# A change to a kernel

A Trainium2 kernel in Tile for eight cores. Each change is traced through the code before it is run; then its result is given, and at the end why.

## The inputs

From the reference program:

~~~python
D_MODEL = 1024
BATCH = 1
SEQ = 512
DEPTH = 2
DEC_BATCH = 1
DEC_SEQ = 256
PAST_LEN = 128
GRID_W = 64
N_EVEN = (DEPTH + 1) // 2
N_ODD = DEPTH // 2
S5_WIDTH = D_MODEL // 2
S5_GROUP = 16
S5_GROUPS = S5_WIDTH // S5_GROUP
S5_STATE = 64
DT_MIN = 1e-3
DT_MAX = 1e-1
NA_HEAD_DIM = 64
NA_HEADS = (D_MODEL // 2) // NA_HEAD_DIM
NA_WIDTH = NA_HEADS * NA_HEAD_DIM
NA_ROWS_MAX = 8
NA_COLS = 16
EVEN_IN = S5_WIDTH + 3 * NA_WIDTH
EVEN_MIX = S5_WIDTH + NA_WIDTH
GQA_HEAD_DIM = 64
GQA_HEADS = D_MODEL // GQA_HEAD_DIM
GQA_KV_HEADS = GQA_HEADS // 4
GQA_GROUP = GQA_HEADS // GQA_KV_HEADS
WINDOW = 128
BLOCK = 128
ODD_IN = (GQA_HEADS + 2 * GQA_KV_HEADS) * GQA_HEAD_DIM
ODD_MIX = GQA_HEADS * GQA_HEAD_DIM
T5_BUCKETS = 32
T5_MAX_DIST = 128
D_FF = 2816
RMS_EPS = 1e-6
NEG_INF = -1e30
kernel_name = 'hybrid_s5_natten_swa_encoder'
~~~

The reference program's inputs, by name, type and shape, before any split over the cores:

~~~text
x_prompt: bfloat16 [1, 512, 1024]
x_sample: bfloat16 [1, 256, 1024]
norm_ffn: bfloat16 [2, 2, 1024]
w_ffn_gate: bfloat16 [2, 2, 1024, 2816]
w_ffn_up: bfloat16 [2, 2, 1024, 2816]
w_ffn_down: bfloat16 [2, 2, 2816, 1024]
norm_mix: bfloat16 [2, 1024]
w_in_even: bfloat16 [1, 1024, 2048]
s5_lam_re: bfloat16 [1, 2, 32, 64]
s5_lam_im: bfloat16 [1, 2, 32, 64]
s5_log_dt: bfloat16 [1, 2, 32]
s5_b_re: bfloat16 [1, 2, 32, 64, 16]
s5_b_im: bfloat16 [1, 2, 32, 64, 16]
s5_c_re: bfloat16 [1, 2, 32, 16, 64]
s5_c_im: bfloat16 [1, 2, 32, 16, 64]
s5_d: bfloat16 [1, 512]
s5_w_glu: bfloat16 [1, 512, 512]
s5_b_glu: bfloat16 [1, 512]
na_rpb: bfloat16 [1, 8, 15, 31]
w_out_even: bfloat16 [1, 1024, 1024]
w_in_odd: bfloat16 [1, 1024, 1536]
gqa_sink: bfloat16 [1, 16]
w_out_odd: bfloat16 [1, 1024, 1024]
t5_table: bfloat16 [32, 16]
norm_final: bfloat16 [1024]
~~~

## The kernel

This version passes the check below. Parts that the changes do not touch are left out, as marked.

~~~python
import numpy as np
from concourse import mybir
import concourse.bass as bass
BF = mybir.dt.bfloat16
F16 = mybir.dt.float16
F32 = mybir.dt.float32
F32R = mybir.dt.float32r
I32 = mybir.dt.int32
AF = mybir.ActivationFunctionType
OP = mybir.AluOpType
AX = mybir.AxisListType
G8 = [list(range(8))]
D = 1024
FF = 2816
TOK = {"P": 64, "S": 32}
MAGIC = 12582912.0
ZW = 96
# ... lines 18 to 25 stand in the diff
        "s5_b_re": (None, None, a, None, None),
        "s5_b_im": (None, None, a, None, None),
        "s5_c_re": (None, None, a, None, None),
        "s5_c_im": (None, None, a, None, None),
        "s5_d": (None, a),
        "na_rpb": (None, a, None, None),
        "gqa_sink": (None, a),
        "t5_table": (None, a),
# ... lines 34 to 44 left out
def _consts():
# ... lines 46 to 50 left out
    for g in range(4):
        for ch in range(16):
            sel[g * 16 + ch, g, 112 + ch] = 1.0
    c["sel"] = sel
    sel2 = np.zeros((128, 8, 176), np.float16)
    for i in range(8):
        for ch in range(16):
            sel2[i * 16 + ch, i, 48 + ch] = 1.0
    c["sel2"] = sel2
    mp = np.full((128, 4, 32), -1e30, np.float32)
    for ct, ws in enumerate((0, 8, 24, 32)):
        for p in range(128):
            q = ct * 16 + p % 16
            st = min(max(q - 8, 0), 48)
            for j in range(32):
                if st <= ws + j < st + 16:
                    mp[p, ct, j] = 0.0
# ... lines 68 to 83 left out
    pw = np.zeros((128, 8, 9), np.float32)
    for q in range(9):
        pw[:, 0:4, q] = q
        pw[:, 4:8, q] = 8 - q
    bi = np.zeros((128, 64), np.float32)
    bi[:] = np.arange(64)
    sg = np.ones((128, 1), np.float32)
    sg[64:] = -1.0
    c["misc"] = np.concatenate([pw.reshape(128, 72), bi, sg], axis=1)
    c["mask"] = np.concatenate([mp.reshape(128, 128), ms.reshape(128, 96)], axis=1).astype(bf)
    return c
def kernel(tc, ins, outs):
    nc = tc.nc
    V, A, PE, SP = nc.vector, nc.scalar, nc.tensor, nc.sync
    consts = {k: nc.inline_tensor(v, name="cst_" + k) for k, v in _consts().items()}
    def mm(out, w, r, start, stop):
        PE.matmul(out, lhsT=w, rhs=r, start=start, stop=stop, skip_group_check=True)
    def bc(ap, shape):
        while ap.ndim < len(shape):
            ap = ap.unsqueeze(ap.ndim)
        return ap.to_broadcast(shape)
    import contextlib
    with contextlib.ExitStack() as es:
        cp = es.enter_context(tc.sbuf_pool(name="cp", bufs=1))
        wp = es.enter_context(tc.sbuf_pool(name="wp", bufs=1))
        ap_ = es.enter_context(tc.sbuf_pool(name="act", bufs=1))
        tp = es.enter_context(tc.sbuf_pool(name="tmp", bufs=2))
        pp = es.enter_context(tc.psum_pool(name="pp", bufs=1))
        ET = mybir.EngineType
        ALL = {ET.PE, ET.Activation, ET.DVE, ET.Pool, ET.SP}
        IO = {ET.Pool, ET.SP}
        cur = [None]
        def region(engines):
            if cur[0] is not None:
                cur[0].__exit__(None, None, None)
            cur[0] = None
            if engines:
                cur[0] = tc.manual_schedule(engines=engines)
                cur[0].__enter__()
# ... lines 123 to 148 stand in the diff
        def load_gu(idx):
            wg = wp.tile([128, 8, 384], BF, name="wg%d%d" % idx, tag="wg", bufs=1)
            wu = wp.tile([128, 8, 384], BF, name="wu%d%d" % idx, tag="wu", bufs=1)
            SP.dma_start(out=wg[:], in_=wslice("w_ffn_gate", idx))
            SP.dma_start(out=wu[:], in_=wslice("w_ffn_up", idx))
            return wg, wu
        gd_ = nc.dram_tensor("gated", [64], BF, kind="Internal")
        gcnt = [0]
        def gate(t):
            g = gcnt[0] % 64
# ... lines 159 to 175 stand in the diff
        ztp = su.tile([128, 8, 208], BF, name="ztp")
        zts = su.tile([128, 4, 192], BF, name="zts")
        V.memset(ztp[:], 0.0)
        V.memset(zts[:], 0.0)
        ldt = su.tile([128, 8], BF, name="ldt")
        PL.dma_start(out=ldt[:], in_=ins["s5_log_dt"][0].rearrange("d g -> (d g)").partition_broadcast(128))
        for k, key in enumerate(("s5_lam_re", "s5_lam_im")):
            PL.dma_start(out=rows[60 + 8 * k:68 + 8 * k, :].rearrange("g (h p) -> g h p", h=2), in_=ins[key][0].rearrange("d g p -> (d g) p").unsqueeze(1).to_broadcast([8, 2, 64]))
        PL.dma_start(out=rows[56:60, :].rearrange("g (j c) -> g j c", j=8), in_=ins["s5_d"][0, :].rearrange("(g c) -> g c", g=4).unsqueeze(1).to_broadcast([4, 8, 16]))
        misc = cp.tile([128, 137], F32, name="misc")
        PL.dma_start(out=misc[:], in_=consts["misc"][:, :])
# ... lines 187 to 200 stand in the diff
        mks = mk[:, 128:224].rearrange("p (a b) -> p a b", a=2)
        onehb = cp.tile([33, 512], BF, name="onehb")
        t5 = cp.tile([32, 2], BF, name="t5")
        bG = cp.tile([128, 2, 386], BF, name="bG")
        zpd = nc.dram_tensor("zpd", [128, 8 * 208], BF, kind="Internal")
        zsd = nc.dram_tensor("zsd", [128, 4 * 192], BF, kind="Internal")
        def mid_loads():
            SP.dma_start(out=bl[0:64, 0], in_=ins["s5_b_re"][0].rearrange("d g p c -> p (d g) c"))
            SP.dma_start(out=bl[64:128, 0], in_=ins["s5_b_im"][0].rearrange("d g p c -> p (d g) c"))
            SP.dma_start(out=bl[0:64, 1], in_=ins["s5_b_im"][0].rearrange("d g p c -> p (d g) c"))
            SP.dma_start(out=bl[64:128, 1], in_=ins["s5_b_re"][0].rearrange("d g p c -> p (d g) c"))
            SP.dma_start(out=crow[:, 0, :], in_=ins["s5_c_re"][0].rearrange("d g c p -> (d g c) p"))
            SP.dma_start(out=crow[:, 1, :], in_=ins["s5_c_im"][0].rearrange("d g c p -> (d g c) p"))
            SP.dma_start(out=onehb[:], in_=consts["oneh"][:, :])
            SP.dma_start(out=t5[:], in_=ins["t5_table"][:, :])
            SP.dma_start(out=mk[:], in_=consts["mask"][:, :])
            for t, c0 in enumerate((512, 1024, 0, 1536)):
                SP.dma_start(out=wie[:, :, t * 64:(t + 1) * 64], in_=ins["w_in_even"][0, :, bass.ds(pid * 64 + c0, 64)].rearrange("(k p) f -> p k f", p=128))
        def late_loads():
            for r in range(4):
                PL.dma_start(out=zts[32 * r:32 * r + 32, :, 128 - 32 * r:159 - 32 * r], in_=ins["na_rpb"][0, 0, 7 - r:11 - r, :].partition_broadcast(32))
            for c in (0, 385):
                PL.dma_start(out=bG[:, :, c], in_=ins["gqa_sink"][0, :].partition_broadcast(128), allow_slow_non_contiguous=True)
            PL.dma_start(out=sel[:], in_=consts["sel"][:, :, :])
# ... lines 225 to 249 stand in the diff
                inc = cc.remote_dma_broadcast_einops(out, inp, remote_sem=recv, **kw)
                cc.wait_inc(recv, inc, acquire=[out])
        def norm_a(s, ci, name, dt=F32):
            T = TOK[s]
            x = X[s]
            sq = tp.tile([128, 8, T], BF, name="sq" + name, tag="sq" + s, bufs=1)
            A.activation(sq[:], x[:], AF.Square)
            xg = tp.tile([128, 8, T], dt, name="xg" + name, tag="xg" + s, bufs=1)
            V.tensor_tensor(xg[:], x[:], bc(cols[:, ci * 8:ci * 8 + 8], [128, 8, T]), OP.mult)
            return sq, xg
        def norm_b(s, sx, dt, name):
            T = TOK[s]
            sq, xg = sx
            ss = psB("ss" + name, (128, T))
            for k in range(8):
                mm(ss[:], ones[:], sq[:, k, :], k == 0, k == 7)
            y = rsq(ss, [128, T], s, name)
            hn = tp.tile([128, 8, T], dt, name="hn" + name, tag="hn" + s, bufs=1)
            for h in range(2):
                V.tensor_tensor(hn[:, 4 * h:4 * h + 4], xg[:, 4 * h:4 * h + 4], y[:].unsqueeze(1).to_broadcast([128, 4, T]), OP.mult)
            return hn
        def rsq(ss, shape, s, name):
            ms = tp.tile(shape, F32, name="ms" + name, tag="ms" + s, bufs=1)
            y = tp.tile(shape, F32, name="y" + name, tag="y" + s, bufs=1)
            a = tp.tile(shape, F32, name="a" + name, tag="a" + s, bufs=1)
            V.tensor_scalar(ms[:], ss[:], 1.0 / D, 1e-6, OP.mult, OP.add)
            V.tensor_scalar(y[:].bitcast(I32), ms[:].bitcast(I32), -0.5, float(0x5f3759df), OP.mult, OP.add)
            for _ in range(2):
                V.scalar_tensor_tensor(a[:], y[:], -0.5, y[:], OP.mult, OP.mult)
                V.tensor_tensor(a[:], a[:], ms[:], OP.mult)
                V.scalar_tensor_tensor(y[:], a[:], 1.5, y[:], OP.add, OP.mult)
            return y
        def norm_ag(s, sx, dt, name):
            T = TOK[s]
            hn = norm_b(s, sx, dt, name)
            out = []
            for h in range(2):
                e_ = ap_.tile([128, 8, 4 * T], dt, name="ev%s%d" % (name, h), tag="ev%s%d" % (s, h), bufs=1)
                collective(s, e_[:], hn[:, 4 * h:4 * h + 4].rearrange("p k t -> p (k t)"), st=(0 if s == "P" else 1) + 2 * h, repeat="R p f -> S p R f")
                out.append(e_[:].rearrange("p r (k t) -> p r k t", k=4))
            return [out[k // 4][:, :, k % 4, :] for k in range(8)]
        def gu_tile(s, ev, wg, wu, send, t, nm):
            T = TOK[s]
            N = 8 * T
            if True:
                g = psA("g" + nm + str(t), (128, N))
                u = psA("u" + nm + str(t), (128, N))
                for ps, w in ((g, wg), (u, wu)):
                    for k in range(8):
                        mm(ps[:], w[:, k, :], ev[k], k == 0, k == 7)
                th = tp.tile([128, N], F32, name="th" + nm + str(t), tag="th" + s)
                A.activation(th[:], g[:], AF.Tanh, scale=0.5)
                V.scalar_tensor_tensor(th[:], th[:], 1.0, g[:], OP.add, OP.mult)
                V.scalar_tensor_tensor(send[:, :, t, :], th[:].rearrange("p (r t) -> p r t", r=8), 0.125, u[:].rearrange("p (r t) -> p r t", r=8), OP.mult, OP.mult)
        def gu_new(s, nm):
            return ap_.tile([128, 8, 3, TOK[s]], F16, name="send" + nm, tag="snd" + s, bufs=1)
        def gu_x(s, send, nm):
            T = TOK[s]
            hr = ap_.tile([128, 8, 3 * T], F16, name="hr" + nm, tag="hr" + s, bufs=1)
            collective(s, hr[:], send[:].rearrange("p r t f -> p r (t f)"), rearrange="R p S f -> S p R f")
            return hr[:].rearrange("p r (t f) -> p r t f", t=3)
        def gate_up(s, ev, wg, wu, nm):
            flush()
            send = gu_new(s, nm)
            for t in range(3):
                gu_tile(s, ev, wg[:, :, t * 128:(t + 1) * 128], wu[:, :, t * 128:(t + 1) * 128], send, t, nm)
            return gu_x(s, send, nm)
        def down_mm(s, acc, hr, wd, k0, k1):
            for kk in range(k0, k1):
                r, t = (kk // 3, kk % 3) if kk < 21 else (7, 2)
                for m in range(8):
                    mm(acc[:, m, :], wd[kk // 2][:, kk % 2, m * 128:(m + 1) * 128], hr[:, r, t, :], kk == 0 and m == 0, kk == 21)
        def wout_mm(s, acc, mix, w, r0, r1):
            for r in range(r0, r1):
                for m in range(8):
                    mm(acc[:, m, :], w[r // 4][:, r % 4, m * 128:(m + 1) * 128], mix[:, r, :], r == 0 and m == 0, r == 7)
        def finish(mmf, n, src, w, scale, ci, dt, nm, mid=None):
            acc = {s: psacc("acc" + nm + s, (128, 8, TOK[s])) for s in "SP"}
            sx = {}
            def upd(s):
                V.scalar_tensor_tensor(X[s][:], acc[s][:], scale, X[s][:], OP.mult, OP.add)
                sx[s] = norm_a(s, ci, nm + s, F32 if dt is not None else BF)
            mmf("S", acc["S"], src["S"], w, 0, n)
            upd("S")
            mmf("P", acc["P"], src["P"], w, 0, n // 2)
            if dt is not None:
                ev["S"] = norm_ag("S", sx["S"], dt, nm + "S")
            else:
                mid("S", sx["S"])
            mmf("P", acc["P"], src["P"], w, n // 2, n)
            upd("P")
            def rest():
                ev["P"] = norm_ag("P", sx["P"], dt, nm + "P")
            if dt is not None:
                pend.append(rest)
            else:
                mid("P", sx["P"])
        pend = []
# ... lines 348 to 367 stand in the diff
            keep = {"bpad", "dg", "trig", "decP", "decS", "PT1", "PT2", "Q1", "Q2", "M0"}
            def small(name, shape=(128, 8), dt=F32):
                return (cp if name in keep else su).tile(list(shape), dt, name=name)
            dtt = small("dtt")
            A.activation(dtt[:], ldt[:], AF.Exp)
            lr, li = small("lr"), small("li")
            V.tensor_tensor(lr[:], lre, dtt[:], OP.mult)
            V.tensor_tensor(li[:], lim, dtt[:], OP.mult)
            f = small("f")
            V.tensor_scalar(f[:], li[:], 1.0 / (2 * np.pi), 0.0, OP.mult, OP.add)
            NPH = 72 + 72 + 8 + 512 + 512
# ... lines 379 to 398 stand in the diff
            SINT = trig[:, 152:664].rearrange("p (a b) -> p a b", a=8)
            COST = trig[:, 664:1176].rearrange("p (a b) -> p a b", a=8)
            yield
            mag = small("mag", (128, 8, 9))
            V.tensor_tensor(mag[:], bc(lr[:], [128, 8, 9]), pw, OP.mult)
            A.activation(mag[:], mag[:], AF.Exp)
            tnh = small("tnh")
            A.activation(tnh[:], lr[:], AF.Tanh, scale=0.5)
            ar, ai = small("ar", (128, 8, 9)), small("ai", (128, 8, 9))
            V.tensor_tensor(ar[:], mag[:], cosq.rearrange("p (a b) -> p a b", a=8), OP.mult)
            V.tensor_tensor(ai[:], mag[:], sinq.rearrange("p (a b) -> p a b", a=8), OP.mult)
            decP = small("decP", (128, 8, 64))
            decS = small("decS", (128, 8, 32))
            DEC = {"P": decP, "S": decS}
# ... lines 413 to 420 stand in the diff
                V.tensor_copy(a1i[:, h:h + 4], ai[:, h:h + 4, q])
                V.tensor_copy(cs1[:, h:h + 4], cosq.rearrange("p (a b) -> p a b", a=8)[:, h:h + 4, q])
            e1, e2, nr = small("e1"), small("e2"), small("nr")
            V.tensor_scalar(e1[:], tnh[:], -1.0, 1.0, OP.mult, OP.add)
            V.reciprocal(e1[:], e1[:])
            V.scalar_tensor_tensor(e1[:], tnh[:], 2.0, e1[:], OP.mult, OP.mult)
            V.tensor_tensor(nr[:], e1[:], cs1[:], OP.mult)
            V.scalar_tensor_tensor(e2[:], sinh_, -2.0, sinh_, OP.mult, OP.mult)
            V.tensor_tensor(nr[:], nr[:], e2[:], OP.add)
            den, crr, cii, tt1 = small("den"), small("crr"), small("cii"), small("tt1")
            V.tensor_tensor(den[:], lre, lre, OP.mult)
            V.tensor_tensor(tt1[:], lim, lim, OP.mult)
            V.tensor_tensor(den[:], den[:], tt1[:], OP.add)
# ... lines 434 to 436 left out
            V.tensor_tensor(crr[:], crr[:], tt1[:], OP.add)
# ... lines 438 to 440 left out
            V.tensor_tensor(cii[:], cii[:], tt1[:], OP.subtract)
            V.scalar_tensor_tensor(cii[:], cii[:], 256.0, den[:], OP.mult, OP.mult)
            yield
            B1, B2 = bl[:, 0], small("B2", (128, 8, 16))
            V.tensor_scalar(B2[:], bl[:, 1], sgn, -1.0, OP.mult, OP.mult)
            bb1, bb2, tb = small("bb1", (128, 8, 16)), small("bb2", (128, 8, 16)), small("tb", (128, 8, 16))
            cb, cib = bc(crr[:], [128, 8, 16]), bc(cii[:], [128, 8, 16])
            V.tensor_tensor(bb1[:], B1, cb, OP.mult)
            V.tensor_tensor(tb[:], B2[:], cib, OP.mult)
            V.tensor_tensor(bb1[:], bb1[:], tb[:], OP.add)
            V.tensor_tensor(bb2[:], B2[:], cb, OP.mult)
            V.tensor_tensor(tb[:], B1, cib, OP.mult)
# ... lines 453 to 471 stand in the diff
            pw_ = psB("ptw", (128, 8, 128), F16)
            for gd in range(8):
                PE.transpose(pw_[:, gd, :], Wp[:, gd].rearrange("p a b -> p (a b)"), identh[:])
            A.copy(PT1[:], pw_[:])
            V.tensor_copy(PT2[:, :, 0:64], pw_[:, :, 64:128])
            V.tensor_scalar(PT2[:, :, 64:128], pw_[:, :, 0:64], -1.0, 0.0, OP.mult, OP.add)
            yield
            crow2 = small("crow2", (128, 128), BF)
            V.tensor_copy(crow2[:, 0:64], crow[:, 1, :])
            V.tensor_copy(crow2[:, 64:128], crow[:, 0, :])
            ptc = psB("ptc", (128, 2, 128), BF)
            PE.transpose(ptc[:, 0, :], crow[:].rearrange("p a b -> p (a b)"), identb[:])
            PE.transpose(ptc[:, 1, :], crow2[:], identb[:])
            C1 = small("C1", (128, 8, 16))
            C2 = small("C2", (128, 8, 16))
            V.tensor_scalar(C1[:].rearrange("p a b -> p (a b)"), ptc[:, 0, :], sgn, 1.0, OP.mult, OP.mult)
            V.tensor_scalar(C2[:].rearrange("p a b -> p (a b)"), ptc[:, 1, :], -1.0, 0.0, OP.mult, OP.add)
            Q1 = small("Q1", (128, 8, 9, 16), F16)
            Q2 = small("Q2", (128, 8, 9, 16), F16)
            for h in (0, 4):
                sh = [128, 4, 9, 16]
# ... lines 493 to 500 stand in the diff
                QE.tensor_tensor(qa[:], c2v, arv, OP.mult)
                QE.tensor_tensor(qb[:], c1v, aiv, OP.mult)
                QE.tensor_tensor(Q2[:, h:h + 4], qa[:], qb[:], OP.subtract)
            yield
            M0 = small("M0", (128, 4, 128), F16)
            dg = small("dg", (128, 4, 128))
            for g in range(4):
                PL.tensor_scalar(dg[:, g], identb[:], dcol[:, g:g + 1], 1.0, OP.mult, OP.mult)
            def build_m0():
                m0p = psB("m0p", (128, 4, 128))
                for g in range(4):
                    for j in range(8):
                        mm(m0p[:, g, 16 * j:128], bpad[:, g, 112 - 16 * j:240 - 16 * j], Q1[:, g, 0:8 - j].rearrange("p a b -> p (a b)"), j == 0, False)
                    for j in range(8):
                        mm(m0p[:, g, 0:16 * (j + 1)], bpad[:, 4 + g, 112 - 16 * j:240 - 16 * j], Q1[:, 4 + g, 8 - j:9].rearrange("p a b -> p (a b)"), False, j == 7)
                V.scalar_tensor_tensor(M0[:], m0p[:], 1.0 / 256, dg[:], OP.mult, OP.add)
            C5["build_m0"] = build_m0
# ... lines 518 to 524 stand in the diff
            C5.update(SINT=SINT, COST=COST, DEC=DEC, PT1=PT1, PT2=PT2, Q1=Q1, Q2=Q2, M0=M0, bP=bP, bS=bS)
        gen = s5_setup()
# ... lines 527 to 553 stand in the diff
            (V.tensor_copy if c == 0 else A.copy)(wie32[:, :, 128 * c:128 * c + 128], wie[:, :, 128 * c:128 * c + 128])
        for _ in gen:
            pass
        finish(down_mm, 22, hr, wd, 2.0, 4, F32R, "m0")
        flush()
        region({ET.PE, ET.Pool, ET.SP})
        SINT, COST, DEC, PT1, PT2, Q1, Q2, M0, bP, bS = (C5[k] for k in ("SINT", "COST", "DEC", "PT1", "PT2", "Q1", "Q2", "M0", "bP", "bS"))
        su_cm.__exit__(None, None, None)
        mp_cm = tc.sbuf_pool(name="mp", bufs=1)
        mp = mp_cm.__enter__()
        bgh = C5["bgh"]
        def even_proj(s, ev):
            T = TOK[s]
            N = 8 * T
            p0 = psA("ep0" + s, (128, N))
            p1 = psA("ep1" + s, (128, N))
            for h in range(2):
                for ps, c in ((p1, 128), (p0, 0)):
                    for k in range(4 * h, 4 * h + 4):
                        mm(ps[:], wie32[:, k, c:c + 128], ev[k], k == 0, k == 7)
# ... lines 574 to 580 left out
            A.mul(q[:].rearrange("p (t r c) -> p t r c", t=nt, r=nr_), p0[0:64, :].rearrange("p (r t c) -> p t r c", t=nt, r=nr_), 0.125)
            V.tensor_copy(k_[:], p0[64:128, :])
            A.copy(v[:], p1[64:128, :])
            return q, k_, u, v
        S5 = {s: {} for s in "PS"}
        def s5_sel(s, u):
            T = TOK[s]
            U = S5[s]["U"] = mp.tile([128, 2, 4, T], F16, name="U" + s)
            up = psA("Up" + s, (128, 4, T))
            for g in range(4):
                for j in range(8):
                    mm(up[:, g, :], sel[:, g, 112 - 16 * j:240 - 16 * j], u[:, j, :], g == 0 and j == 0, j == 7)
            A.copy(U[:, 0], up[:])
            V.tensor_copy(U[:, 1], up[:, :, ::-1])
        def s5_v(s):
            T = TOK[s]
            U = S5[s]["U"]
            v1 = psA("V1" + s, (128, 8, T))
            v2 = psA("V2" + s, (128, 8, T))
# ... lines 600 to 662 left out
        def na_score(s, p):
            nt, kw, wss, bias = NAP[s]
            q, k_, _, _ = pr[s]
# ... lines 666 to 681 left out
        def na_vt(s):
            nt, kw, wss, bias = NAP[s]
            _, _, _, v = pr[s]
# ... lines 685 to 738 left out
        SP.dma_start(out=wglu[:], in_=ins["s5_w_glu"][0].rearrange("(r p) f -> p r f", p=128))
        woe = [wp.tile([128, 4, D], BF, name="woe%d" % h, tag="big", bufs=2) for h in range(2)]
# ... lines 741 to 743 left out
        wd = load_d((0, 1), ev["P"])
# ... lines 745 to 768 left out
        woo = [wp.tile([128, 4, D], BF, name="woo%d" % h, tag="big", bufs=2) for h in range(2)]
        def load_odd():
            gate(ev["P"][7][0:1, 0, 0:1])
            for t, src in enumerate((pid * 128, 1024 + (pid // 2) * 64, 1280 + (pid // 2) * 64)):
                w = 128 if t == 0 else 64
                o = (0, 128, 192)[t]
                SP.dma_start(out=wio[:, :, o:o + w], in_=ins["w_in_odd"][0, :, bass.ds(src, w)].rearrange("(k p) f -> p k f", p=128))
        pend.append(load_odd)
        def gqa_bias():
            t5b = ap_.tile([33, 2, 128], BF, name="t5b")
            V.memset(t5b[:], 1.0)
            V.tensor_copy(t5b[0:32], bc(t5[:], [32, 2, 128]))
            tvd = nc.dram_tensor("tvd", [2, 128, 512], BF, kind="Internal")
            for h in range(2):
                tv = psB("tv%d" % h, (128, 512))
                mm(tv[:], t5b[:, h], onehb[:], True, True)
                tvs = ap_.tile([128, 512], BF, name="tvs%d" % h, tag="tvs")
                A.copy(tvs[:], tv[:])
                nc.gpsimd.dma_start(out=tvd[h], in_=tvs[:])
                nc.gpsimd.dma_start(out=bG[:, h, 1:385], in_=bass.AP(tvd, h * 65536 + 128, [[511, 128], [1, 384]]))
        def ffn(idx, gu, wd, ci, nxt, final_out=None, lw=True, mid=None):
            nm = "%d%d" % idx
            gun = None
            for s in "SP":
                hr[s] = gate_up(s, ev[s], gu[0], gu[1], nm + s)
                if s == "S" and mid is not None:
                    mid()
            if nxt is not None:
                gun = load_gu(nxt)
            finish(down_mm, 22, hr, wd, 2.0, ci, F16 if nxt is not None else None, "d" + nm, final_out)
            wdn = []
            if nxt is not None and lw:
                pend.append(lambda: wdn.extend(load_d(nxt, ev["P"])))
            return gun, wdn
        wd10, wd11 = [], []
        pend.append(lambda: load_d((1, 0), ev["P"], wb, wd10, 0, 8))
        gu10, _ = ffn((0, 1), gu01, wd, 2, (1, 0), lw=False, mid=gqa_bias)
        pend.append(lambda: load_d((1, 0), ev["P"], wb, wd10, 8, 11))
        pend.append(lambda: load_d((1, 1), ev["P"], None, wd11, 0, 5))
        gu11, _ = ffn((1, 0), gu10, wd10, 5, (1, 1), lw=False)
        wb_cm.__exit__(None, None, None)
        mp_cm = tc.sbuf_pool(name="mp2", bufs=1)
        mp = mp_cm.__enter__()
        wd = wd11
        def load_woo():
            gate(ev["P"][7][0:1, 0, 0:1])
            for rr in range(2):
# ... lines 816 to 823 stand in the diff
            T = TOK[s]
            N = 8 * T
            p0 = psA("op0" + s, (128, N))
            p1 = psA("op1" + s, (128, N))
            for h in range(2):
                for ps, c in ((p1, 128), (p0, 0)):
                    for k in range(4 * h, 4 * h + 4):
                        mm(ps[:], wio[:, k, c:c + 128], ev[k], k == 0, k == 7)
# ... lines 832 to 835 left out
            A.copy(k_[64:128, :], p1[0:64, :])
            A.mul(q[:], p0[:], 0.125)
            V.tensor_copy(v[:], p1[64:128, :])
            return q, k_, v
        def odd_vt(s):
            nb = TOK[s] // 16
            v = pr[s][2]
            vt = psB("ovt" + s, (128, nb, 64), F16)
            vts = VT[s] = mp.tile([128, nb, 64], F16, name="ovts" + s)
            for b in range(nb):
                PE.transpose(vt[:, b, :], v[:, b * 128:(b + 1) * 128], identh[0:64, 0:64])
            A.copy(vts[:], vt[:])
        GQ = {}
        VT = {}
        osd = {s: mp.tile([128, 8, TOK[s]], F16, name="osd" + s) for s in "SP"}
        def geo(s, n):
            nb = TOK[s] // 16
            b0, b1 = max(0, n - 1), min(nb, n + 2)
            c0 = 129 if n == 0 else 0
            c1 = 257 if n == nb - 1 else (386 if n == 0 else 385)
            return nb, b0, b1, c0, c1, 1 + (b0 - n + 1) * 128, (b1 - b0) * 128
        def g_score(s, n, h):
            nb, b0, b1, c0, c1, kc0, nk = geo(s, n)
            q, k_, _ = pr[s]
            nm = "g%s%d%d" % (s, n, h)
            hs = slice(64 * h, 64 * h + 64)
            sc = psA("sc" + nm, (128, 386))
            mm(sc[:, c0:c1], identb[:], bG[:, h, c0:c1], True, False)
            mm(sc[:, kc0:kc0 + nk], q[hs, n * 128:(n + 1) * 128], k_[hs, b0 * 128:b1 * 128], False, True)
            mx = mp.tile([128, 1], F32, name="mx" + nm, tag="mx", bufs=3)
            V.tensor_reduce(mx[:], sc[:, c0:c1], AX.X, OP.max, negate=True)
            pe = GQ[s, n, h] = mp.tile([128, 386], F16, name="pe" + nm, tag="pe", bufs=4)
# ... lines 868 to 871 left out
        def g_rest(s, n):
            nb, b0, b1, c0, c1, kc0, nk = geo(s, n)
# ... lines 874 to 926 left out
        def final_out(s, sx):
            i, T = "PS".index(s), TOK[s]
            sq, xg = sx
            pt = psB("fo" + s, (T, 8, 128), BF)
            for k in range(8):
                PE.transpose(pt[:, k, :], xg[:, k, :], identb[:])
            ss = psB("ssf" + s, (T, 1))
# ... lines 934 to 947 left out
~~~

## The check

Each version is built for the chip and then run in the instruction-level simulator with its race detector on. The run must end, and the outputs must be finite and agree with the reference within bounds. A version can fail by a data race, a semaphore race, a deadlock, NaN or inf, wrong values, a read of memory that it has not written, or a refusal by the build. The simulator fills memory that was never written with NaN and refuses most reads of bytes that still belong to an earlier tile. Tile gives a tile its slot at its first write; tiles of one tag take their slots in the order in which the code first writes them, while other ready work may be reordered; a deadlock over slots is found when the kernel is built.

## Change 1, to the kernel above

~~~diff
--- before.py
+++ after.py
@@ -18,8 +18,6 @@
 def input_shard_spec():
     a = ("core_a", "core_b", "hbm")
     return {
-        "x_prompt": (None, a, None),
-        "x_sample": (None, a, None),
         "s5_lam_re": (None, None, a, None),
         "s5_lam_im": (None, None, a, None),
         "s5_log_dt": (None, None, a),
@@ -123,26 +121,23 @@
         region(ALL)
         su_cm = tc.sbuf_pool(name="su", bufs=1)
         su = su_cm.__enter__()
-        def dump(name, t):
-            pass
         def psA(name, shape=(128, 512), dt=F32):
             return pp.tile(list(shape), dt, name=name, tag="A", bufs=4)
         def psacc(name, shape, dt=F32):
             return pp.tile(list(shape), dt, name=name, tag="acc", bufs=2)
         def psB(name, shape, dt=F32):
             return pp.tile(list(shape), dt, name=name, tag="B", bufs=2)
+        xa = {}
+        xa["S"] = [su.tile([128, 2, D], BF, name="xaS", tag="xaS")]
+        SP.dma_start(out=xa["S"][0][:], in_=ins["x_sample"][0].rearrange("(b p) d -> p b d", p=128))
         pid = SP.partition_id()
-        xr = {}
-        for s, key in (("P", "x_prompt"), ("S", "x_sample")):
-            xr[s] = su.tile([TOK[s], D], BF, name="xr" + s)
-            SP.dma_start(out=xr[s][:], in_=ins[key][0, :, :])
         identb = cp.tile([128, 128], BF, name="identb")
         A.dma_start(out=identb[:], in_=consts["ident"][:, :])
         rows = su.tile([80, 128], BF, name="rows")
         A.dma_start(out=rows[0:32, :], in_=ins["norm_ffn"][:, :, :].rearrange("a b (k p) -> (a b k) p", p=128))
-        SP.dma_start(out=rows[32:48, :], in_=ins["norm_mix"][:, :].rearrange("a (k p) -> (a k) p", p=128))
+        A.dma_start(out=rows[32:48, :], in_=ins["norm_mix"][:, :].rearrange("a (k p) -> (a k) p", p=128))
+        A.dma_start(out=rows[48:56, :], in_=ins["norm_final"][:].rearrange("(k p) -> k p", p=128))
         A.dma_start(out=rows[76:80, :], in_=ins["s5_b_glu"][0].rearrange("(k p) -> k p", p=128))
-        SP.dma_start(out=rows[48:56, :], in_=ins["norm_final"][:].rearrange("(k p) -> k p", p=128))
         def wslice(key, idx):
             off = (pid * 384 - (pid // 7) * 256).with_bounds(min_val=0, max_val=2432)
             return ins[key][idx[0], idx[1], :, bass.ds(off, 384)].rearrange("(k p) f -> p k f", p=128)
@@ -159,17 +154,26 @@
             gcnt[0] += 1
             v = t.bitcast(BF) if t.dtype != BF else t
             SP.dma_start(out=gd_[g:g + 1].unsqueeze(0), in_=v[0:1, 0:1])
-        def load_d(idx, first, pool=None, ch=None, lo=0, hi=11):
+        def load_d(idx, first, pool=None, ch=None, lo=0, hi=11, lag=2):
             ch = [] if ch is None else ch
-            gate(first[7][0:1, 0, 0:1])
+            if first is not None:
+                gate(first[7][0:1, 0, 0:1])
             for c in range(lo, hi):
-                if c >= lo + 2:
-                    gate(ch[c - 2][0:1, 0, 0:1])
+                if c >= lo + lag:
+                    gate(ch[c - lag][0:1, 0, 0:1])
                 t = (pool or wp).tile([128, 2, D], BF, name="wd%d%d_%d" % (idx[0], idx[1], c), tag="wd", bufs=11)
                 SP.dma_start(out=t[:], in_=ins["w_ffn_down"][idx[0], idx[1], c * 256:(c + 1) * 256, :].rearrange("(k p) f -> p k f", p=128))
                 ch.append(t)
             return ch
         gu00 = load_gu((0, 0))
+        xa["P"] = []
+        for h in range(2):
+            xa["P"].append(su.tile([128, 2, D], BF, name="xaP%d" % h, tag="xaP%d" % h))
+            SP.dma_start(out=xa["P"][h][:], in_=ins["x_prompt"][0, 256 * h:256 * h + 256, :].rearrange("(b p) d -> p b d", p=128))
+        xr = su.tile([96, D], BF, name="xr")
+        for o, (s, key) in ((0, ("P", "x_prompt")), (64, ("S", "x_sample"))):
+            T = TOK[s]
+            SP.dma_start(out=xr[o:o + T, :], in_=ins[key][0, bass.ds(pid * T, T), :])
         PL = nc.gpsimd
         ones = cp.tile([128, 128], BF, name="ones")
         V.memset(ones[:], 1.0)
@@ -187,14 +191,14 @@
         pw = misc[:, 0:72].rearrange("p (a b) -> p a b", a=8)
         bidx = misc[:, 72:136]
         sgn = misc[:, 136:137]
-        for r in range(8):
+        def ztp_loads():
+          for r in range(8):
             PL.dma_start(out=ztp[16 * r:16 * r + 16, :, 144 - 16 * r:175 - 16 * r], in_=ins["na_rpb"][0, 0, 7 - r:15 - r, :].partition_broadcast(16))
         crow = su.tile([128, 2, 64], BF, name="crow")
         bl = su.tile([128, 2, 8, 16], BF, name="bl")
         sel = cp.tile([64, 4, 240], F16, name="sel")
         sel2 = cp.tile([128, 8, 176], F16, name="sel2")
         wie = wp.tile([128, 8, 256], BF, name="wie", tag="wi")
-        bpz = su.tile([128, 4, 8, 32], BF, name="bpz")
         bsz = su.tile([128, 2, 4, 48], BF, name="bsz")
         mk = su.tile([128, 224], BF, name="mk")
         mkp = mk[:, 0:128].rearrange("p (a b) -> p a b", a=4)
@@ -225,25 +229,21 @@
             PL.dma_start(out=sel2[:], in_=consts["sel2"][:, :, :])
             PL.dma_start(out=zpd[:, :], in_=ztp[:].rearrange("p a b -> p (a b)"))
             PL.dma_start(out=zsd[:, :], in_=zts[:].rearrange("p a b -> p (a b)"))
+        def later_loads():
+            bpz = C5["bpz"] = su.tile([128, 4, 8, 32], BF, name="bpz", tag="rbc")
             for ct, ws in enumerate((0, 8, 24, 32)):
                 PL.dma_start(out=bpz[:, ct], in_=bass.AP(zpd, 159 + ws - 16 * ct, [[8 * 208 - 1, 128], [208, 8], [1, 32]]))
             for qt, ws in enumerate((0, 16)):
                 PL.dma_start(out=bsz[:, qt], in_=bass.AP(zsd, 143 + ws - 32 * qt, [[4 * 192 - 1, 128], [192, 4], [1, 48]]))
         identh = cp.tile([128, 128], F16, name="identh")
         X = {}
-        def xstart(s):
-            T = TOK[s]
-            X[s] = ap_.tile([128, 8, T], F32, name="X" + s)
-            pt = psB("xt" + s, (128, 8, T), BF)
+        def xstart():
+            pt = psB("xt", (128, 8, 96), BF)
             for k in range(8):
-                PE.transpose(pt[:, k, :], xr[s][:, k * 128:(k + 1) * 128], identb[0:T, 0:T])
-            V.tensor_copy(X[s][:], pt[:])
-        xstart("S")
-        cols = cp.tile([128, 56], F32, name="cols")
-        pt = psA("rowsT", (128, 56), BF)
-        PE.transpose(pt[:], rows[0:56, :], identb[0:56, 0:56])
-        V.tensor_copy(cols[:], pt[:])
-        xstart("P")
+                PE.transpose(pt[:, k, :], xr[:, k * 128:(k + 1) * 128], identb[0:96, 0:96])
+            for o, s in ((0, "P"), (64, "S")):
+                X[s] = ap_.tile([128, 8, TOK[s]], F32, name="X" + s)
+                V.tensor_copy(X[s][:], pt[:, :, o:o + TOK[s]])
         def collective(s, out, inp, st=None, **kw):
             with tc.collective(replica_groups=G8, shared_outs=[out], sems=1, stream=st if st is not None else (0 if s == "P" else 1)) as cc:
                 (recv,) = cc.sems
@@ -348,20 +348,56 @@
         def flush():
             while pend:
                 pend.pop(0)()
-        ev = {}
         V.tensor_copy(identh[:], identb[:])
-        sx0 = {s: norm_a(s, 0, "n0" + s) for s in "SP"}
-        for s in "SP":
-            ev[s] = norm_ag(s, sx0[s], F32R, "n0" + s)
-        late_loads()
-        mid_loads()
-        wd = load_d((0, 0), ev["P"])
+        cols = cp.tile([128, 56], F32, name="cols")
+        cols2 = cp.tile([128, 24], F32, name="cols2")
+        pt = psB("rowsT", (128, 80), BF)
+        PE.transpose(pt[:], rows[:, :], identb[0:80, 0:80])
+        V.tensor_copy(cols[:], pt[:, 0:56])
+        V.tensor_copy(cols2[:], pt[:, 56:80])
+        ones32 = su.tile([128, 128], F32R, name="ones32")
+        V.tensor_copy(ones32[:], ones[:])
+        evt = {s: [ap_.tile([128, 4, 8 * TOK[s]], F32R, name="ev0%s%d" % (s, h), tag="ev%s%d" % (s, h), bufs=1) for h in range(2)] for s in "SP"}
+        ev = {s: [evt[s][k // 4][:, k % 4, :] for k in range(8)] for s in "SP"}
+        xts, rbc = {"S": [], "P": []}, {}
+        def x_tr(s, j):
+            nb = TOK[s] // 16
+            nk = 4 if s == "S" else 2
+            t = psacc("xt%s%d" % (s, j), (128, nk, 8 * TOK[s]), BF)
+            for kk in range(nk):
+                k = j * nk + kk
+                for b in range(nb):
+                    PE.transpose(t[:, kk, b * 128:(b + 1) * 128], xa[s][b // 2][:, b % 2, k * 128:(k + 1) * 128], identb[:])
+            xts[s].append(t)
+        def x_rstd(s):
+            nb = TOK[s] // 16
+            ss = su.tile([128, nb], F32, name="ss0" + s)
+            for b in range(nb):
+                if b % 2 == 0:
+                    ja = su.tile([128, D], BF, name="ja%s%d" % (s, b), tag="ja")
+                    A.activation(ja[:], xa[s][b // 2][:, b % 2, :], AF.Square, accum_out=ss[:, b:b + 1])
+                else:
+                    jv = su.tile([128, D], BF, name="jv%s%d" % (s, b), tag="jv")
+                    V.scalar_tensor_tensor(jv[:], xa[s][b // 2][:, b % 2, :], 1.0, xa[s][b // 2][:, b % 2, :], OP.mult, OP.mult, accum_out=ss[:, b:b + 1])
+            y = rsq(ss, [128, nb], s, "0" + s)
+            dgr = su.tile([128, nb, 128], F32R, name="dgr" + s, tag="dgr")
+            for b in range(nb):
+                V.tensor_scalar(dgr[:, b], identb[:], y[:, b:b + 1], 1.0, OP.mult, OP.mult)
+            return dgr
+        def x_bc(s, dgr):
+            nb = TOK[s] // 16
+            rb = psB("rb" + s, (128, 8 * TOK[s]))
+            for b in range(nb):
+                mm(rb[:, b * 128:(b + 1) * 128], ones32[:], dgr[:, b], b == 0, True)
+            rbc[s] = su.tile([128, 8 * TOK[s]], F32, name="rbc" + s, tag="rbc")
+            A.copy(rbc[s][:], rb[:])
+        def x_ev(s, j):
+            nk = 4 if s == "S" else 2
+            for kk in range(nk):
+                k = j * nk + kk
+                V.scalar_tensor_tensor(ev[s][k], xts[s][j][:, kk, :], cols[:, k:k + 1], rbc[s][:], OP.mult, OP.mult)
         C5 = {}
         def s5_setup():
-            cols2 = cp.tile([128, 24], F32, name="cols2")
-            pt = psB("rowsT2", (128, 80), BF)
-            PE.transpose(pt[:], rows[:, :], identb[0:80, 0:80])
-            V.tensor_copy(cols2[:], pt[:, 56:80])
             bgh = C5["bgh"] = cp.tile([128, 4], F32, name="bgh")
             V.tensor_scalar(bgh[:], cols2[:, 20:24], 0.5, 0.0, OP.mult, OP.add)
             dcol, lre, lim = cols2[:, 0:4], cols2[:, 4:12], cols2[:, 12:20]
@@ -379,20 +415,20 @@
             phrd = su.tile([128, 2, NPH], F32, name="phrd", tag="su")
             ph, rd = phrd[:, 0], phrd[:, 1]
             def frac(o, n):
-                V.tensor_scalar(rd[:, o:o + n], ph[:, o:o + n], MAGIC, -MAGIC, OP.add, OP.add)
-                V.tensor_tensor(ph[:, o:o + n], ph[:, o:o + n], rd[:, o:o + n], OP.subtract)
+                PL.tensor_scalar(rd[:, o:o + n], ph[:, o:o + n], MAGIC, -MAGIC, OP.add, OP.add)
+                PL.tensor_tensor(ph[:, o:o + n], ph[:, o:o + n], rd[:, o:o + n], OP.subtract)
             fb = bc(f[:], [128, 8, 9])
-            V.tensor_tensor(ph[:, 0:72].rearrange("p (a b) -> p a b", a=8), fb, pw, OP.mult)
-            V.tensor_scalar(ph[:, 72:144], ph[:, 0:72], 0.25, 0.0, OP.add, OP.add)
-            V.tensor_scalar(ph[:, 144:152], f[:], 0.5, 0.0, OP.mult, OP.add)
+            PL.tensor_tensor(ph[:, 0:72].rearrange("p (a b) -> p a b", a=8), fb, pw, OP.mult)
+            PL.tensor_scalar(ph[:, 72:144], ph[:, 0:72], 0.25, 0.0, OP.add, OP.add)
+            PL.tensor_scalar(ph[:, 144:152], f[:], 0.5, 0.0, OP.mult, OP.add)
             frac(0, 152)
+            ph8 = small("ph8")
+            PL.tensor_copy(ph8[:, 0:4], ph[:, 0:72].rearrange("p (a b) -> p a b", a=8)[:, 0:4, 8])
+            PL.tensor_copy(ph8[:, 4:8], ph[:, 0:72].rearrange("p (a b) -> p a b", a=8)[:, 4:8, 0])
+            PL.tensor_tensor(ph[:, 152:664].rearrange("p (a b) -> p a b", a=8), bc(ph8[:], [128, 8, 64]), bidx.unsqueeze(1).to_broadcast([128, 8, 64]), OP.mult)
+            PL.tensor_scalar(ph[:, 664:1176], ph[:, 152:664], 0.25, 0.0, OP.add, OP.add)
+            frac(152, 1024)
             yield
-            ph8 = small("ph8")
-            V.tensor_copy(ph8[:, 0:4], ph[:, 0:72].rearrange("p (a b) -> p a b", a=8)[:, 0:4, 8])
-            V.tensor_copy(ph8[:, 4:8], ph[:, 0:72].rearrange("p (a b) -> p a b", a=8)[:, 4:8, 0])
-            V.tensor_tensor(ph[:, 152:664].rearrange("p (a b) -> p a b", a=8), bc(ph8[:], [128, 8, 64]), bidx.unsqueeze(1).to_broadcast([128, 8, 64]), OP.mult)
-            V.tensor_scalar(ph[:, 664:1176], ph[:, 152:664], 0.25, 0.0, OP.add, OP.add)
-            frac(152, 1024)
             trig = small("trig", (128, NPH))
             A.activation(trig[:], ph, AF.Sin, scale=6.283185)
             sinq, cosq, sinh_ = trig[:, 0:72], trig[:, 72:144], trig[:, 144:152]
@@ -413,8 +449,8 @@
             for s in "PS":
                 n = 8 * TOK[s] // 8
                 for h, q in ((0, 8), (4, 0)):
-                    V.tensor_copy(DEC[s][:, h:h + 4, :], bc(mag[:, h:h + 4, q], [128, 4, n]))
-                V.memset(DEC[s][:, :, 0:1], 0.0)
+                    PL.tensor_copy(DEC[s][:, h:h + 4, :], bc(mag[:, h:h + 4, q], [128, 4, n]))
+                PL.memset(DEC[s][:, :, 0:1], 0.0)
             yield
             a1i, cs1 = small("a1i"), small("cs1")
             for h, q in ((0, 1), (4, 7)):
@@ -453,19 +489,19 @@
             V.tensor_tensor(bb2[:], bb2[:], tb[:], OP.subtract)
             yield
             bpad = small("bpad", (128, 8, 240), F16)
-            V.memset(bpad[:], 0.0)
-            V.tensor_copy(bpad[:, :, 112:128], bb1[:])
-            Wp = small("Wp", (128, 8, 8, 16), F16)
-            twa = su.tile([128, 4, 8, 16], F32, name="twa", tag="qa0")
-            twb = su.tile([128, 4, 8, 16], F32, name="twb", tag="qb0")
+            PL.memset(bpad[:], 0.0)
+            PL.tensor_copy(bpad[:, :, 112:128], bb1[:])
+            Wp = su.tile([128, 8, 8, 16], F16, name="Wp", tag="jv")
+            twa = su.tile([128, 4, 8, 16], F32, name="twa", tag="xaP0")
+            twb = su.tile([128, 4, 8, 16], F32, name="twb", tag="xaP1")
             for h in (0, 4):
                 if h == 0:
                     arv, aiv = ar[:, 0:4, 7::-1], ai[:, 0:4, 7::-1]
                 else:
                     arv, aiv = ar[:, 4:8, 8:0:-1], ai[:, 4:8, 8:0:-1]
-                V.tensor_tensor(twa[:], bb1[:, h:h + 4].unsqueeze(2).to_broadcast([128, 4, 8, 16]), bc(arv, [128, 4, 8, 16]), OP.mult)
-                V.tensor_tensor(twb[:], bb2[:, h:h + 4].unsqueeze(2).to_broadcast([128, 4, 8, 16]), bc(aiv, [128, 4, 8, 16]), OP.mult)
-                V.tensor_tensor(Wp[:, h:h + 4], twa[:], twb[:], OP.add)
+                PL.tensor_tensor(twa[:], bb1[:, h:h + 4].unsqueeze(2).to_broadcast([128, 4, 8, 16]), bc(arv, [128, 4, 8, 16]), OP.mult)
+                PL.tensor_tensor(twb[:], bb2[:, h:h + 4].unsqueeze(2).to_broadcast([128, 4, 8, 16]), bc(aiv, [128, 4, 8, 16]), OP.mult)
+                PL.tensor_tensor(Wp[:, h:h + 4], twa[:], twb[:], OP.add)
             yield
             PT1 = small("PT1", (128, 8, 128), F16)
             PT2 = small("PT2", (128, 8, 128), F16)
@@ -493,8 +529,8 @@
                 QE = V if h == 0 else PL
                 arv, aiv = bc(ar[:, h:h + 4], sh), bc(ai[:, h:h + 4], sh)
                 c1v, c2v = C1[:, h:h + 4].unsqueeze(2).to_broadcast(sh), C2[:, h:h + 4].unsqueeze(2).to_broadcast(sh)
-                qa = su.tile(sh, F32, name="qa%d" % h, tag="qa%d" % h)
-                qb = su.tile(sh, F32, name="qb%d" % h, tag="qb%d" % h)
+                qa = su.tile(sh, F32, name="qa%d" % h, tag="xaP0" if h == 0 else "xaS")
+                qb = su.tile(sh, F32, name="qb%d" % h, tag="xaP1" if h == 0 else "ja")
                 QE.tensor_tensor(qa[:], c1v, arv, OP.mult)
                 QE.tensor_tensor(qb[:], c2v, aiv, OP.mult)
                 QE.tensor_tensor(Q1[:, h:h + 4], qa[:], qb[:], OP.add)
@@ -518,7 +554,7 @@
             yield
             bP = cp.tile([128, 4, 8, 32], BF, name="bP")
             for ct in range(4):
-                PL.tensor_tensor(bP[:, ct], bpz[:, ct], mkp[:, ct].unsqueeze(1).to_broadcast([128, 8, 32]), OP.add)
+                PL.tensor_tensor(bP[:, ct], C5["bpz"][:, ct], mkp[:, ct].unsqueeze(1).to_broadcast([128, 8, 32]), OP.add)
             bS = cp.tile([128, 2, 4, 48], BF, name="bS")
             for qt in range(2):
                 PL.tensor_tensor(bS[:, qt], bsz[:, qt], mks[:, qt].unsqueeze(1).to_broadcast([128, 4, 48]), OP.add)
@@ -527,27 +563,58 @@
         hr, snd = {}, {s: gu_new(s, "00" + s) for s in "PS"}
         w32 = {}
         def conv(t):
-            w32[t] = wp.tile([128, 2, 8, 128], F32R, name="gu32_%d" % t, tag="big", bufs=2)
+            if t < 2:
+                w = wp.tile([128, 2, 8, 128], F32R, name="gu32_%d" % t, tag="big", bufs=2)
+                w32[t] = w[:, 0], w[:, 1]
             for i in range(2):
                 for k in range(0, 8, 4):
-                    (V.tensor_copy if i == 0 else A.copy)(w32[t][:, i, k:k + 4], gu00[i][:, k:k + 4, t * 128:(t + 1) * 128])
+                    A.copy(w32[t][i][:, k:k + 4], gu00[i][:, k:k + 4, t * 128:(t + 1) * 128])
+        def conv2a():
+            w32[2] = [wp.tile([128, 8, 128], F32R, name="gu32_2%d" % i, tag="wd", bufs=11) for i in range(2)]
+        def conv2b():
+            conv(2)
+        def gut(s, t):
+            gu_tile(s, ev[s], w32[t][0], w32[t][1], snd[s], t, "00" + s)
+        x_tr("S", 0)
+        x_tr("S", 1)
+        dgS = x_rstd("S")
+        x_bc("S", dgS)
         conv(0)
+        x_ev("S", 0)
+        x_ev("S", 1)
+        next(gen, None)
+        ztp_loads()
+        late_loads()
+        mid_loads()
         conv(1)
-        for _ in range(3):
-            next(gen, None)
-        def gut(s, t):
-            gu_tile(s, ev[s], w32[t][:, 0], w32[t][:, 1], snd[s], t, "00" + s)
+        conv2a()
+        wd = load_d((0, 0), None, lag=4)
         gut("S", 0)
+        dgP = x_rstd("P")
+        x_tr("P", 0)
+        x_tr("P", 1)
+        next(gen, None)
+        conv2b()
         gut("S", 1)
+        x_bc("P", dgP)
+        x_ev("P", 0)
+        x_ev("P", 1)
+        gut("S", 2)
+        x_tr("P", 2)
+        x_tr("P", 3)
+        x_ev("P", 2)
+        x_ev("P", 3)
         next(gen, None)
+        next(gen, None)
+        next(gen, None)
+        hr["S"] = gu_x("S", snd["S"], "00S")
         gut("P", 0)
-        conv(2)
+        xstart()
+        gut("P", 1)
         next(gen, None)
-        gut("P", 1)
-        gut("S", 2)
-        hr["S"] = gu_x("S", snd["S"], "00S")
+        later_loads()
+        gut("P", 2)
         next(gen, None)
-        gut("P", 2)
         hr["P"] = gu_x("P", snd["P"], "00P")
         wie32 = wp.tile([128, 8, 256], F32R, name="wie32", tag="big", bufs=2)
         for c in range(2):
@@ -816,8 +883,6 @@
                 SP.dma_start(out=woo[rr][:], in_=ins["w_out_odd"][0, 512 * rr:512 * rr + 512, :].rearrange("(r p) f -> p r f", p=128))
             load_d((1, 1), ev["P"], None, wd11, 5, 11)
         pend.append(load_woo)
-        for s in "PS":
-            dump("x4" + s, X[s][:])
         flush()
         region({ET.PE, ET.Pool, ET.SP})
         def odd_proj(s, ev):
~~~

### Trace

1. The diff, in order.
 - `input_shard_spec`: `x_prompt` and `x_sample` are no longer sharded, so each core holds all tokens.
 - Prologue: `xaS` [128,2,1024] BF (4 KiB); the `norm_mix` and `norm_final` row loads go from SP to the A queue.
 - `load_d`: optional first gate, and `lag`. New `xaP0`, `xaP1` (4 KiB each) and one `xr` [96,1024].
 - `ztp_loads` and `later_loads` become functions; `bpz` moves to tag "rbc".
 - `xstart` makes both X tiles from one transposed bank.
 - The first norm and all-gather are replaced by `x_tr`, `x_rstd`, `x_bc`, `x_ev`, writing `ev` locally (tags acc, B, dgr, rbc, ja, jv, evS*/evP*).
 - `s5_setup`: work moves from V to Pool, `ph8` moves earlier, and scratch goes to tags xaP0, xaP1, xaS, ja, jv.
 - `conv`: the third gate/up slice moves from tag "big" (2 slots) to "wd" (11 slots). The main sequence is reordered and `dump` is removed.

2. Sharding. Does `ins[key][0, bass.ds(pid * T, T), :]` name the old shard? For P, pid 0 takes rows 0 to 63 and pid 7 takes rows 448 to 511; for S, pid 7 takes 224 to 255. `w_in_even` is already sliced by `pid * 64 + c0`, and the old gather laid rank r at columns r*T. The new `ev` has column = global token, the same order. This closes.

3. `xstart`. `pt` is (128,8,96) BF = 1536 bytes, inside one 2 KiB bank. Each transpose takes 96 partitions with `identb[0:96, 0:96]`; rows 0:64 and 64:96 of `xr` are both written by the loop over `(0, ...P), (64, ...S)`. X is first needed by `upd` in `finish`, after `xstart()`. This closes.

4. `x_tr`. S: nk 4 × 256 × 2 = 2048 bytes; P: 2 × 512 × 2 = 2048 bytes, each one bank. The tag "acc" has two slots. The order is xtS0, xtS1, `x_ev("S", 0)`, `x_ev("S", 1)`, xtP0, xtP1, `x_ev("P", 0)`, `x_ev("P", 1)`, xtP2, xtP3. Each third tile comes after the last reader of the tile two before it. No cycle here.

5. `x_bc`. `ones32` times the diagonal `dgr[:, b]` gives y[n] on every output partition. `start` is true only for b == 0. For P four disjoint 128-column groups fill 512 fp32 = one bank. The Trainium skill's PSUM page says a first matmul clears the bits of the whole bank, and later ones without the flag overwrite where the bit is clear. So b = 1..3 overwrite. Closed.

6. `x_ev`. `V.scalar_tensor_tensor(ev[s][k], xts[s][j][:, kk, :], cols[:, k:k + 1], rbc[s][:], ...)` has one tensor input from PSUM and the other from SBUF, which the same page permits. `cols` is written from `rowsT` before. `k = j * nk + kk` covers 0..7 for S (2×4) and P (4×2). Pool's new operands (`ph`, `rd`, `mag`, `bb1`, `ar`) are all SBUF tiles, so Pool never touches PSUM.

7. Reused su tags: does any later tile ask for a slot while its older holder still has readers ahead? The generator pieces, by `yield`: 1 phases, 2 trig, 3 decay, 4 coefficients, 5 bb1/bb2, 6 `Wp` with twa/twb, 7 PT1. The `next(gen, None)` calls come: first after `x_ev("S", 1)`, second after `x_tr("P", 1)`, third to fifth after `x_ev("P", 3)`, sixth after `gut("P", 1)`, seventh after `later_loads()`. So `twa` on "xaP0" is first written in piece 6, after `x_tr("P", 3)`, the last reader of xaP0/xaP1. `Wp` on "jv" follows jvP3; `qa4` on "xaS" and `qb4` on "ja" come after piece 7. `bpz` on "rbc" is written in `later_loads`, after `x_ev("P", 3)` and before the tail of `gen` reads `C5["bpz"]`. All close.

8. The "big" tag. Holders are w32[0] and w32[1]; the third is `wie32`, written after `gut("P", 0)`, which is the last reader of w32[0]. Closed.

9. The "wd" tag, 11 slots of 4 KiB; `[128, 8, 128]` F32R is 8×128×4 = 4096 bytes, so sizes match. The calls run:
 `conv2a()`: `w32[2] = [wp.tile(..., tag="wd", bufs=11) for i in range(2)]`, no write.
 `wd = load_d((0, 0), None, lag=4)`: lo = 0, hi = 11, pool None, so wp. It writes c = 0 (slot 1), c = 1, ..., c = 5 after a gate on ch[1], ..., c = 10 (slot 11).
 `conv2b()`: `A.copy(w32[2][i][:, k:k + 4], ...)`, the first write of the two tiles.
 The question is which tiles hold the slots. Tile gives a slot at the first write, not at the `tile()` call, so `conv2a()` reserves nothing. In written order the eleven `wd00_c` tiles come first and take all eleven slots. `gu32_20` is twelfth and `gu32_21` thirteenth.

10. When does a slot come free? The gates read `ch[c - 4]` only, and are not the last access. The last readers of `wd00_0` are the `down_mm` matmuls `wd[kk // 2][:, kk % 2, ...]` at kk = 0 and 1, run by `finish(down_mm, 22, hr, wd, ...)` for S and then for P. So `gu32_20` waits for matmuls in `finish`.

11. Can those matmuls run first? They read `hr["S"][:, r, t, :]`, made by `gu_x("S", snd["S"], "00S")`, which sends all three t of `snd["S"]`. Slice t = 2 is written by `gut("S", 2)`, whose matmuls take `w32[2][0]` and `w32[2][1]`, the tiles that have no slot. The cycle is: copy into `gu32_20` → needs release of `wd00_0` → needs `down_mm` → needs `hr["S"]` → needs `gut("S", 2)` → needs `gu32_20`. The data edges alone close it, so no reordering can open it. `region(ALL)` also fixes the engines' order, with PE's `gut("S", 2)` ahead of `finish`.

12. Was it different before? There `w32[2]` took a "big" slot after `gut("P", 0)` had finished w32[0], so the eleven `wd` tiles had the tag to themselves. The change adds two tiles to a full tag and puts their first write after the eleven loads. No other "wd" holder precedes, and `wb` is not passed in this call. Thus no twelfth slot exists.

13. Remaining places. `gate(first[7][0:1, 0, 0:1])` would misindex the new two-dimensional `ev`, but the first `load_d` passes None and later ones follow `norm_ag`, which restores three dimensions. The su pool gains about 5 to 6 KiB (xa, ja, jv, dgr, rbc, ones32 against the old qa/qb slots, Wp, bpz and xr); its total is not formed here. The moved `zpd` writes stay after `ztp_loads()` in program order. No value fault was found.

14. Weighing. The only certain fault is the slot cycle of steps 9 to 11, which holds on every schedule and is met when the scheduler allocates slots at build. A space refusal is possible but has no printed support. The forecast is a deadlock over the "wd" slots, found at build.

Verdict before the run: it deadlocks (chance of passing: 4 in 100).

### Result

The version deadlocked.

~~~text
concourse.bass_interp.DeadlockException: Deadlock detected!
Tile gu32_20_289 (needed by I-387, InstTensorCopy from kernel.py::571) is waiting for a slot of tag 'wd' of pool 'wp' (bufs=11); all of that tag's slots are held by wd00_0_291, wd00_10_318, wd00_1_293, wd00_2_295, wd00_3_297, wd00_4_300, wd00_5_303, wd00_6_306, wd00_7_309, wd00_8_312, wd00_9_315.
If the tiles on a line above must be live at the same time, raise bufs= for their tag or give some of them another tag.
Core 0, ins I-388, InstTensorCopy from kernel.py::571 deadlocked waiting for instruction I-387, InstTensorCopy from kernel.py::571 to start in instruction I-388
Core 0, ins I-389, InstTensorCopy from kernel.py::571 deadlocked waiting for instruction I-387, InstTensorCopy from kernel.py::571 to start in instruction I-389
Core 0, ins I-410, InstActivation from kernel.py::301 deadlocked waiting for instruction I-390, InstTensorCopy from kernel.py::571 to start in instruction I-410
Core 0, ins I-411, InstTensorScalarPtr from kernel.py::302 deadlocked waiting for instruction I-410, InstActivation from kernel.py::301 to complete in instruction I-411
Core 0, ins I-412, InstTensorScalarPtr from kernel.py::303 deadlocked waiting for instruction I-411, InstTensorScalarPtr from kernel.py::302 to complete in instruction I-412
Core 0, ins I-419, InstTensorCopy from kernel.py::393 deadlocked waiting for instruction I-410, InstActivation from kernel.py::301 to start in instruction I-419
Core 0, ins I-420, InstTensorScalarPtr from kernel.py::398 deadlocked waiting fo
~~~

## Trying a fix

Steps 9 to 11 already found this fault. The message confirms them: `gu32_20_289`, needed by I-387, waits for tag 'wd' (bufs=11), all held by `wd00_0_291` to `wd00_10_318`. A repair must leave two slots free for `w32[2]` until `gut("P", 2)` has read it.

~~~diff
--- before.py
+++ after.py
@@ -589,5 +589,5 @@
         conv(1)
         conv2a()
-        wd = load_d((0, 0), None, lag=4)
+        wd = load_d((0, 0), None, hi=9, lag=4)
         gut("S", 0)
         dgP = x_rstd("P")
@@ -615,4 +615,5 @@
         later_loads()
         gut("P", 2)
+        load_d((0, 0), None, None, wd, 9, 11, lag=4)
         next(gen, None)
         hr["P"] = gu_x("P", snd["P"], "00P")
~~~

Nine chunks and the two `gu32_2` tiles make eleven holders. Chunks 9 and 10 follow `gut("P", 2)`, the last reader of both, and that call needs no chunk of `wd`, so the cycle is gone. `finish` still receives all eleven chunks in order. The new risk is small; what the build stopped short of showing weighs more: unprinted lines, races among the reused tags, and values. Chance of passing: 77 in 100.

The patched version passed the check.

The run confirms that no slot cycle is left and that the su pool fits, with no race and values in bounds; the patched version was not run on a chip. It cures the fault and gives up the early loads of chunks 9 and 10 and their `lag` gates, since `c >= lo + lag` is false at `lo` = 9. "A repair must leave two slots free" is too strong: another tag for the two `gu32_2` tiles would also break the cycle.

## Why change 1 failed

The deciding rule comes from the check's description: a tile gets its slot at its first write. `conv2a()` only calls `wp.tile`, so it reserves nothing before `load_d`. Before the change `w32[2]` used tag "big", so the eleven early loads had "wd" to themselves.

On a chip. The build stops while the instructions are being ordered, so no program exists and nothing reaches a chip.

The trace in hindsight. The forecast was right, and by the real cause; steps 9 to 11 decided it, and they hold. The remark in step 11 that `region(ALL)` fixes the engines' order rested on a call whose behaviour is not printed; the cycle does not need it. Its words "the data edges alone close it" say too much: one link is the wait for a slot, and the written order of the first writes within the tag fixes that link. The space doubt of steps 13 and 14 about the su pool is settled for the patched version, which keeps that growth and passed. The trace named no second fault, and the run showed none.

To carry over. When a change adds tiles to an existing tag, list all of that tag's tiles by first write, not by `tile()` call, and count them against `bufs`. Where one exceeds the count, check that an earlier holder can be released, its last reader included, before that tile is written; a reader may depend on the tile through data, through an engine's order or through another slot.
